# A change to a kernel

A Trainium2 kernel in raw Bass. Each change is traced through the code before it is run; then its result is given, and at the end why.

## The inputs

From the reference program:

~~~python
D_MODEL = 2048
BATCH = 1
SEQ = 512
DEPTH = 1
CTX_LEN = 256
GRID_W = 64
MIX_W = 2 * D_MODEL
SSD_W = MIX_W // 2
SSD_HEADS = 32
SSD_HEAD_DIM = SSD_W // SSD_HEADS
SSD_GROUPS = 8
SSD_STATE = 128
SSD_CHUNK = 128
CONV_W = 5
MLP_W = MIX_W - SSD_W
MLP_GROUPS = 16
MLP_GROUP_DIM = MLP_W // MLP_GROUPS
MLP_CHUNK = 128
GN = SSD_GROUPS * SSD_STATE
XBC_W = SSD_W + 2 * GN
DT_W = 2 * SSD_HEADS
IN_W = XBC_W + DT_W + SSD_W + 3 * MLP_W
EPS = 1e-6
HEAD_DIM = 128
SB_HEADS = D_MODEL // (2 * HEAD_DIM)
RET_HEADS = D_MODEL // (2 * HEAD_DIM)
SB_WIDTH = SB_HEADS * HEAD_DIM
RET_WIDTH = RET_HEADS * HEAD_DIM
MIX_WIDTH = SB_WIDTH + RET_WIDTH
IN_WIDTH = 4 * SB_WIDTH + 4 * RET_WIDTH
Q_BLOCK = 128
RET_CHUNK = 128
ROPE_BASE = 10000.0
_drawn_inputs = setup_inputs
def setup_inputs(seed=0):
    out = dict(first_inputs(seed))
    for name, value in second_inputs(seed + 1).items():
        if name != "x":
            out[name + "_2"] = value
    return out
def setup_inputs(seed=0):
    import zlib
    import numpy as np
    out = dict(_drawn_inputs(seed))
    spreads = {}
    factors = {'ctx': 6.051,
     'c_ctx': 6.034,
     'b_ada': 4.282,
     'g_post': 3.134,
     'conv_b': 8.0,
     'd_skip': 5.066,
     'g_ssd': 4.557,
     'g_v': 8.0,
     'b_s': 5.276,
     'g_mlp': 4.682,
     'norm_gain_2': 4.261,
     'sb_q_gain_2': 8.0,
     'sb_k_gain_2': 8.0,
     'ret_norm_gain_2': 8.0}
    for name, (base, spread) in spreads.items():
        noise = np.random.default_rng([zlib.crc32(name.encode()), seed]).standard_normal(out[name].shape)
        drawn = base * np.exp(spread * noise) if base else spread * noise
        out[name] = __import__('jax').numpy.asarray(drawn.astype(out[name].dtype))
    for name, factor in factors.items():
        out[name] = (out[name] * factor).astype(out[name].dtype)
    return out
~~~

## The kernel

This version passes the check below. Parts that the changes do not touch are left out, as marked.

~~~python
from collections import deque
import numpy as np
import concourse.bass as bass
from concourse import mybir
F32 = mybir.dt.float32
F32R = mybir.dt.float32r
ALU = mybir.AluOpType
ACT = mybir.ActivationFunctionType
AXX = mybir.AxisListType.X
EPS = 1e-6
KB = 1024
PAR = {}
_at = 0
for _n, _w in (("conv_w", 160), ("conv_b", 32), ("c", 32), ("g_pre", 16), ("b_ada", 32), ("d_skip", 16),
               ("g_ssd", 16), ("g_v", 16), ("g_mlp", 16), ("ng2", 16), ("b_ada2", 32), ("qg", 1), ("kg", 1),
               ("rg", 8), ("c2", 16), ("dt_bias", 64), ("a_log", 64)):
    PAR[_n] = (_at, _at + _w)
    _at += _w
NPAR = _at
CST = {}
_at = 0
for _n, _w in (("ident", 128), ("ones", 128), ("onesd", 128), ("triF", 128), ("triB", 128), ("triS", 128),
               ("maskL", 128), ("mhalf", 1), ("fold", 64), ("fold4", 2)):
    CST[_n] = (_at, _at + _w)
    _at += _w
NCST = _at
class Queue:
    def __init__(self, name, sem):
        self.name, self.sem, self.n, self.items, self.seen = name, sem, 0, [], {}
    def wait(self, tokens):
        for t in tokens:
            if t is None:
                continue
            if isinstance(t, list):
                self.wait(t)
                continue
            sem, v = t
            if self.seen.get(id(sem), 0) < v:
                self.seen[id(sem)] = v
                self.items.append(("wait", sem, v))
    def go(self, fn, waits=(), sig=True):
        self.wait(waits)
        if sig:
            self.n += 1
            self.items.append(("op", fn, self.sem, 1))
            return (self.sem, self.n)
        self.items.append(("op", fn, None, 0))
        return None
    def now(self):
        return (self.sem, self.n)
    def emit(self, h):
        for it in self.items:
            if it[0] == "wait":
                h.wait_ge(it[1], it[2])
            else:
                ins = it[1](h)
                if it[2] is not None:
                    ins.then_inc(it[2], it[3])
class DSem:
    def __init__(self, sem):
        self.sem, self.n = sem, 0
    def dma(self, q, out, in_, waits=()):
        q.wait(waits)
        self.n += 16
        q.items.append(("op", lambda h: h.dma_start(out, in_), self.sem, 16))
        return (self.sem, self.n)
class Slots:
    def __init__(self, aps, sems=None, first=()):
        self.aps, self.sems = aps, sems
        self.free = [list(first) for _ in aps]
        self.idle = deque(range(len(aps)))
    def take(self):
        i = self.idle.popleft()
        return i, self.aps[i], self.free[i]
    def give(self, i, tokens):
        self.free[i] = tokens
        self.idle.append(i)
def build(nc, I, out):
    sems = {}
    def sem(name):
        sems[name] = nc.alloc_semaphore(name)
        return sems[name]
    pe, dve, act, pool, sp = (Queue(n, sem("s_" + n)) for n in ("pe", "dve", "act", "pool", "sp"))
    def ds(name):
        return DSem(sem("d_" + name))
    BASE = 16 * KB + 128
    def at(name, off, shape, dt=F32):
        n = 4
        for s in shape[1:]:
            n *= s
        assert off + n <= 206 * KB, (name, off, n)
        return nc.alloc_sbuf_tensor_at(name, shape, dt, offset=BASE + int(off))[:]
    def mem(name, shape, off, dt=F32):
        n = 4
        for s in shape[1:]:
            n *= s
        return at(name, off, shape, dt), off + (n + 31) // 32 * 32
    def TT(q, o, a, b, op, *w):
        return q.go(lambda h: h.tensor_tensor(o, a, b, op), w)
    def TS(q, o, a, s1, s2, op0, op1, *w):
        if op1 is None:
            return q.go(lambda h: h.tensor_scalar(o, a, s1, None, op0), w)
        return q.go(lambda h: h.tensor_scalar(o, a, s1, s2, op0, op1), w)
    def STT(o, a, s, b, op0, op1, *w):
        return dve.go(lambda h: h.scalar_tensor_tensor(out=o, in0=a, scalar=s, in1=b, op0=op0, op1=op1), w)
    def POW(o, *w):
        mh = C("mhalf")[0:o.shape[0], :].to_broadcast(list(o.shape))
        return pool.go(lambda h: h.tensor_tensor(o, o, mh, ALU.pow), w)
    def CP(o, a, *w):
        return dve.go(lambda h: h.tensor_copy(o, a), w)
    def AC(o, a, f, *w, scale=1.0, bias=None, acc=None):
        kw = {"scale": scale}
        if bias is not None:
            kw["bias"] = bias
        if acc is not None:
            kw["accum_out"] = acc
        return act.go(lambda h: h.activation(o, a, f, **kw), w)
    def MM(o, l, r, start, stop, *w, sig=False, chk=False):
        return pe.go(lambda h: h.matmul(o, l, r, start=start, stop=stop, skip_group_check=chk), w, sig)
    def TR(o, a, idn, *w, sig=False):
        return pe.go(lambda h: h.transpose(o, a, idn), w, sig)
    HH = at("HH", 0, [128, 16, 512], F32R)
    HL = at("HL", 32 * KB, [128, 16, 512], F32R)
    CH = at("CH", 64 * KB, [128, 16, 256], F32R)
    CL = at("CL", 80 * KB, [128, 16, 256], F32R)
    RAW = [at(f"RAW{i}", (96 + 4 * i) * KB, [128, 1024]) for i in range(3)]
    WH = [at(f"WH{i}", (108 + 4 * i) * KB, [128, 1024], F32R) for i in range(4)]
    WL = [at(f"WL{i}", (124 + 4 * i) * KB, [128, 1024], F32R) for i in range(4)]
    par, o = mem("par", [128, NPAR], 140 * KB)
    cst, o = mem("cst", [128, NCST], o)
    small, o = mem("small", [128, 640], o)
    WA = (o + 31) // 32 * 32
    VA = 64 * KB
    PB = [nc.alloc_psum_tensor(f"PB{i}", [128, 512], F32)[:] for i in range(8)]
    bankfree = [[] for _ in range(8)]
    owner = [None] * 8
    class Banks:
        def __init__(self, ids):
            self.idle = deque(ids)
            for i in ids:
                owner[i] = self
        def take(self):
            b = self.idle.popleft()
            return b, PB[b], bankfree[b]
    def drop(b, *tokens):
        bankfree[b] = list(tokens)
        owner[b].idle.append(b)
    def P(name, i=0, n=None):
        a, b = PAR[name]
        return par[:, a + i:(b if n is None else a + i + n)]
    def C(name):
        a, b = CST[name]
        return cst[:, a:b]
    ident, ones, onesd = C("ident"), C("ones"), C("onesd")
    s_at = [0]
    def sm(n):
        a = s_at[0]
        s_at[0] += n
        assert s_at[0] <= 640
        return small[:, a:a + n]
    def dram(name, shape):
        return nc.dram_tensor(name, shape, F32, kind="Internal").ap()
    S1 = dram("S1", [32, 128, 768])
    ZS = dram("ZS", [16, 128, 512])
    UZ = dram("UZ", [16, 128, 512])
    VT = dram("VT", [16, 128, 4, 128])
    R1 = dram("R1", [64, 512])
    R2 = dram("R2", [64, 512])
    SY = dram("SY", [32, 128, 512])
    GT = dram("GT", [2, 128, 2048])
    d_par, d_cst = ds("par"), ds("cst")
    t_par = d_par.dma(pool, par, I["par"])
    t_cst = d_cst.dma(pool, cst, I["cst"])
    raw_sem = [ds(f"raw{i}") for i in range(3)]
    raw_free = [[] for _ in range(3)]
    hl_free = [[] for _ in range(4)]
    class Weights:
        def __init__(self):
            self.src, self.made, self.used, self.tok = [], 0, 0, {}
        def make(self):
            u = self.made
            i, r = u % 4, u % 3
            self.made += 1
            t = raw_sem[r].dma(sp, RAW[r], self.src[u], [raw_free[r]])
            a = AC(WH[i], RAW[r], ACT.Copy, t, hl_free[i])
            b = TT(dve, WL[i], RAW[r], WH[i].bitcast(F32), ALU.subtract, t, a, hl_free[i])
            raw_free[r] = [a, b]
            hl_free[i] = []
            self.tok[u] = [a, b]
        def get(self):
            u = self.used
            self.used += 1
            while self.made < min(len(self.src), u + 3):
                self.make()
            return u % 4, self.tok.pop(u)
    W = Weights()
    sc = sm(32)
    t_sc = AC(sc, P("c"), ACT.Silu, t_par)
    sc2 = sm(16)
    t_sc2 = AC(sc2, P("c2"), ACT.Silu, t_par)
    scv = sc.rearrange("p (t j) -> p t j", j=2)
    XN = at("XN", 0, [128, 16, 512])
    XC = at("XC", VA, [128, 16, 256])
    scs = at("scs", WA + 42 * KB, [128, 16, 4], F32R)
    scd = at("scd", WA + 42 * KB + 256, [128, 16, 4])
    t_scs = [AC(scs[:, :, 0:2], scv, ACT.Copy, t_sc)]
    t_scs.append(TT(dve, scs[:, :, 2:4], scv, scs[:, :, 0:2].bitcast(F32), ALU.subtract, t_scs))
    t_scd = dve.go(lambda h: h.memset(scd, 0.0))
    t_scd = CP(scd[:, :, 0:2], scv, t_scd, t_sc)
    au = [at(f"aus{j}", (32 + 4 * j) * KB, [128, 1024]) for j in range(8)]
    au += [at(f"aus{8 + j}", (80 + 4 * j) * KB, [128, 1024]) for j in range(4)]
    auslot = Slots(au + RAW, [ds(f"aus{j}") for j in range(12)] + raw_sem)
    given_up = {}
    xs = [at(f"xs{i}", WA + 8 * KB * i, [128, 2048]) for i in range(3)]
    junk = at("junk", WA + 24 * KB, [128, 2048])
    rowb = [at(f"rowb{i}", WA + 32 * KB + 2 * KB * i, [128, 512]) for i in range(2)]
    hf = [at(f"hf{i}", WA + 36 * KB + 3 * KB * i, [128, 768]) for i in range(2)]
    xs_sem = [ds(f"xs{i}") for i in range(3)]
    xs_free = [[], [], []]
    ss = sm(8)
    rr = sm(8)
    epsc = sm(1)
    t_eps = dve.go(lambda h: h.memset(epsc, EPS))
    nb_rows = Banks([0, 1])
    nb_tr = Banks([2, 3, 4, 5])
    last_xn = []
    def norm_tile(i):
        s = i % 3
        src = I["x"][0, i * 128:(i + 1) * 128, :] if i < 4 else I["ctx"][0, (i - 4) * 128:(i - 3) * 128, :]
        t = xs_sem[s].dma(pool, xs[s], src, [xs_free[s]])
        a = AC(junk, xs[s], ACT.Square, t, act.now(), acc=ss[:, i:i + 1])
        b = TS(pool, rr[:, i:i + 1], ss[:, i:i + 1], 1.0 / 2048, EPS, ALU.mult, ALU.add, a)
        b = POW(rr[:, i:i + 1], b)
        c = TS(dve, xs[s], xs[s], rr[:, i:i + 1], None, ALU.mult, None, b, a)
        for q in range(4):
            n, bank, w = nb_tr.take()
            for j in range(4):
                t = 4 * q + j
                tk = TR(bank[:, j * 128:(j + 1) * 128], xs[s][:, t * 128:(t + 1) * 128], ident,
                        c, t_cst, w, sig=(j == 3))
            dst = XN[:, 4 * q:4 * q + 4, i * 128:(i + 1) * 128] if i < 4 else \
                XC[:, 4 * q:4 * q + 4, (i - 4) * 128:(i - 3) * 128]
            srcp = bank.rearrange("p (t k) -> p t k", t=4)
            e = CP(dst, srcp, tk) if q % 2 else AC(dst, srcp, ACT.Copy, tk)
            drop(n, e)
            last_xn.append(e)
        xs_free[s] = [tk]
    mod = sm(64)
    modv = mod.rearrange("p (t j) -> p t j", j=2)
    Am = sm(32)
    Amv = Am.rearrange("p (t j) -> p t j", j=2)
    hf_free = [[], []]
    t_h = []
    W.src += [I["w_in_t"][u] for u in range(192)]
    def modulate(p, w_mod):
        g = slice(4 * p, 4 * p + 4)
        t_A = STT(Amv[:, g, :], modv[:, 16 + 4 * p:20 + 4 * p, :], 1.0,
                  P("g_pre", 4 * p, 4).unsqueeze(2).to_broadcast([128, 4, 2]), ALU.add, ALU.mult, w_mod, t_par)
        for t in range(4 * p, 4 * p + 4):
            b = hf[t % 2]
            a1 = TS(dve, b[:, 0:512], XN[:, t, :], Amv[:, t, 0:1], modv[:, t, 0:1], ALU.mult, ALU.add,
                    t_A, last_xn, hf_free[t % 2])
            a2 = TS(pool, b[:, 512:768], XC[:, t, :], Amv[:, t, 1:2], modv[:, t, 1:2], ALU.mult, ALU.add,
                    t_A, last_xn, hf_free[t % 2])
            h1 = AC(HH[:, t, :], b[:, 0:512], ACT.Copy, a1)
            h2 = AC(CH[:, t, :], b[:, 512:768], ACT.Copy, a2)
            l1 = TT(dve, HL[:, t, :], b[:, 0:512], HH[:, t, :].bitcast(F32), ALU.subtract, h1,
                    given_up[2 * p + t % 4 // 2])
            l2 = TT(pool, CL[:, t, :], b[:, 512:768], CH[:, t, :].bitcast(F32), ALU.subtract, h2, given_up[8 + p])
            hf_free[t % 2] = [h1, h2, l1, l2]
            t_h.append([h1, h2, l1, l2])
    col_bank = PB[7]
    rows_free = [[], []]
    t_mod = []
    nsplit = 0
    ahead = deque()
    order = [nb * 8 + kk for nb in (0, 4, 1, 5, 2, 6, 3, 7) for kk in range(8)]
    leaving = set()
    def give_place(i, tokens):
        if i in leaving:
            given_up[i] = tokens
        else:
            auslot.give(i, tokens)
    def leave(p):
        for j in (2 * p, 2 * p + 1, 8 + p):
            leaving.add(j)
            if j in auslot.idle:
                auslot.idle.remove(j)
                given_up[j] = auslot.free[j]
    def load_ahead():
        while order and auslot.idle:
            i, buf, w = auslot.take()
            ahead.append((i, buf, auslot.sems[i].dma(sp, buf, I["w_ada_s"][order.pop(0)], [w])))
    for step_, nb in enumerate((0, 4, 1, 5, 2, 6, 3, 7)):
        n, bank, w = nb_rows.take()
        if step_ in (2, 3, 5, 6):
            leave({2: 0, 3: 1, 5: 2, 6: 3}[step_])
        for kk in range(8):
            load_ahead()
            i, buf, t = ahead.popleft()
            if kk in (1, 4, 7):
                for j in range(2):
                    tk = MM(bank[0:4, :], scd[:, 2 * kk + j, :], buf[:, j * 512:(j + 1) * 512],
                            False, kk == 7 and j == 1, t, t_scd, w, sig=(j == 1))
                give_place(i, [tk])
            else:
                q = nsplit % 4
                nsplit += 1
                a = AC(WH[q], buf, ACT.Copy, t, hl_free[q])
                b = TT(dve, WL[q], buf, WH[q].bitcast(F32), ALU.subtract, t, a, hl_free[q])
                give_place(i, [a, b])
                for j in range(2):
                    for m, part in enumerate((WH, WL)):
                        tk = MM(bank[0:4, :], scs[:, 2 * kk + j, :], part[q][:, j * 512:(j + 1) * 512],
                                kk == 0 and j == 0 and m == 0, False, a, b, t_scs, w, sig=(j == 1 and m == 1))
                hl_free[q] = [tk]
        e = CP(rowb[nb % 2][0:4, :], bank[0:4, :], tk, rows_free[nb % 2])
        drop(n, e)
        if step_ < 3:
            norm_tile(2 * step_)
            norm_tile(2 * step_ + 1)
        if step_ == 2:
            for j in range(6):
                auslot.aps.append(xs[j // 2][:, (j % 2) * 1024:(j % 2) * 1024 + 1024])
                auslot.sems.append(ds(f"aux{j}"))
                auslot.free.append([])
                auslot.give(15 + j, xs_free[j // 2])
        for j in range(4):
            col = (nb * 4 + j) * 2
            tk = MM(col_bank[:, col:col + 2], rowb[nb % 2][0:4, j * 128:(j + 1) * 128], C("fold4")[0:4, :],
                    True, True, e, t_cst, sig=(j == 3))
        rows_free[nb % 2] = [tk]
        a = TT(dve, modv[:, 4 * nb:4 * nb + 4, :], col_bank[:, 8 * nb:8 * nb + 8].rearrange("p (t j) -> p t j", j=2),
               P("b_ada", 4 * nb, 4).unsqueeze(2).to_broadcast([128, 4, 2]), ALU.add, tk, t_par)
        t_mod.append(a)
        if step_ in (3, 4, 6, 7):
            p = {3: 0, 4: 1, 6: 2, 7: 3}[step_]
            if step_ == 7:
                for j in range(3):
                    raw_free[j] = auslot.free[12 + j]
                while len(W.tok) < 3:
                    W.make()
            modulate(p, t_mod)
    bankfree[7] = [a]
    def t_unit(i, wt, k4, banks, hw, ctxb=None, ctw=None):
        wh = WH[i].rearrange("p (t c) -> p t c", t=4)
        wl = WL[i].rearrange("p (t c) -> p t c", t=4)
        for tt in range(4):
            t = 4 * k4 + tt
            for m in range(2):
                st = t == 0
                en = t == 15
                lh, ll = wh[:, tt, m * 128:(m + 1) * 128], wl[:, tt, m * 128:(m + 1) * 128]
                w = [wt, hw(t)]
                MM(banks[m], lh, HH[:, t, :], st, False, w)
                if ctxb is not None:
                    cb = ctxb[:, m * 256:(m + 1) * 256]
                    MM(cb, lh, CH[:, t, :], st and m == 0, False, ctw, chk=True)
                    MM(cb, lh, CL[:, t, :], False, False, chk=True)
                MM(banks[m], lh, HL[:, t, :], False, False)
                last = tt == 3 and m == 1
                tk = MM(banks[m], ll, HH[:, t, :], False, en, sig=last)
                if ctxb is not None:
                    tk = MM(cb, ll, CH[:, t, :], False, en, chk=True, sig=last)
        return tk
    def v_unit(i, wt, k4, banks, hw):
        wh = WH[i].rearrange("p (t c) -> p t c", t=4)
        wl = WL[i].rearrange("p (t c) -> p t c", t=4)
        for tt in range(4):
            t = 4 * k4 + tt
            for k in range(4):
                ob = banks[k // 2][:, (k % 2) * 256:(k % 2) * 256 + 256]
                st = t == 0 and k % 2 == 0
                en = t == 15
                xh, xl = HH[:, t, k * 128:(k + 1) * 128], HL[:, t, k * 128:(k + 1) * 128]
                MM(ob, xh, wh[:, tt, :], st, False, wt, hw(t), chk=True)
                MM(ob, xh, wl[:, tt, :], False, False, chk=True)
                tk = MM(ob, xl, wh[:, tt, :], False, en, chk=True, sig=(tt == 3 and k == 3))
        return tk
    def o_unit(i, wt, k2, nk, banks, hw):
        wh = WH[i].rearrange("p (t c) -> p t c", t=2)
        wl = WL[i].rearrange("p (t c) -> p t c", t=2)
        for tt in range(2):
            t = 2 * k2 + tt
            for k in range(4):
                xh, xl = HH[:, t, k * 128:(k + 1) * 128], HL[:, t, k * 128:(k + 1) * 128]
                MM(banks[k], xh, wh[:, tt, :], t == 0, False, wt, hw(t))
                MM(banks[k], xh, wl[:, tt, :], False, False)
                tk = MM(banks[k], xl, wh[:, tt, :], False, t == nk - 1, sig=(tt == 1 and k == 3))
        return tk
    hw1 = lambda t: t_h[t]
    o = WA
    zp, zc, ca, so = [], [], [], []
    for i in range(2):
        x_, o = mem(f"zp{i}", [128, 8, 68], o)
        zp.append(x_)
        x_, o = mem(f"zc{i}", [128, 260], o)
        zc.append(x_)
        x_, o = mem(f"ca{i}", [128, 768], o)
        ca.append(x_)
        x_, o = mem(f"so{i}", [128, 768], o)
        so.append(x_)
    AU = [None, None]
    ada_at = o
# ... lines 405 to 407 left out
    BR, GR = [None, None], [None, None]
# ... lines 409 to 416 left out
    zero_tok = []
    prev = [pe.now(), t_h[15]]
    for i in range(2):
        zero_tok.append(dve.go(lambda h, i=i: h.memset(zp[i], 0.0), prev))
        zero_tok.append(dve.go(lambda h, i=i: h.memset(zc[i], 0.0), prev))
    so_sem = [ds("so0"), ds("so1")]
    so_free, zp_free, ca_free = [[], []], [[], []], [[], []]
    nb6 = Banks([0, 1, 2, 3, 4, 5])
    S1tok = [None] * 32
    au_sem = [ds("au0"), ds("au1")]
    br_sem, gr_sem = [ds("br0"), ds("br1")], [ds("gr0"), ds("gr1")]
    ao_sem = [ds("ao0"), ds("ao1")]
    mod2 = sm(32)
    ada_state = {}
    def row_load(piece, q):
        j, sl, rw = q % 2, slice(q * 512, (q + 1) * 512), 0 if piece == 0 else 2
        f = [ada_state.get(("rows", j)), prev]
        t = [br_sem[j].dma(pool, BR[j], I["rows"][rw:rw + 1, sl].broadcast_to([128, 512]), f)]
        if piece == 0:
            t.append(gr_sem[j].dma(pool, GR[j], I["rows"][1:2, sl].broadcast_to([128, 512]), f))
        return t
    def ada_piece(piece):
        vec = scv[:, :, 0:1] if piece == 0 else sc2.unsqueeze(2)
        prev_acc = ada_state.get("free", [])
        for t in range(16):
            i = t % 2
            src = I["w_ada"][0, t * 128:(t + 1) * 128, 4096:6144] if piece == 0 else \
                I["w_ada_2"][0, t * 128:(t + 1) * 128, (piece - 1) * 2048:piece * 2048]
            tok = au_sem[i].dma(pool, AU[i], src, [ada_state.get(i), prev if piece == 0 and t < 2 else None])
            if t == 0:
                a = TS(dve, AACC, AU[i], vec[:, t, :], None, ALU.mult, None, tok, t_sc, t_sc2, prev_acc)
            else:
                a = STT(AACC, AU[i], vec[:, t, :], AACC, ALU.mult, ALU.add, tok, a)
            ada_state[i] = [a]
            yield
        if piece in (0, 3):
            rows = {0: row_load(piece, 0), 1: row_load(piece, 1)}
            yield
            for q in range(4):
                n, bank, w = ada_banks.take()
                tk = MM(bank, ones, AACC[:, q * 512:(q + 1) * 512], True, True, a, t_cst, w, sig=True)
                sl = slice(q * 512, (q + 1) * 512)
                j = q % 2
                e = TT(dve, aout[j], bank, BR[j], ALU.add, tk, rows[q], ada_state.get(("ao", j)))
                drop(n, e)
                if piece == 0:
                    e = TT(dve, aout[j], aout[j], GR[j], ALU.mult, e, rows[q])
                ada_state[("rows", j)] = [e]
                if q < 2:
                    rows[q + 2] = row_load(piece, q + 2)
                d = ao_sem[j].dma(pool, GT[0 if piece == 0 else 1, :, sl], aout[j], [e])
                ada_state[("ao", j)] = [d]
                ada_state.setdefault(("gt", piece), []).append(d)
                ada_state["free"] = [tk]
                yield
        else:
            n, bank, w = ada_banks.take()
            for j in range(16):
                tk = MM(bank[:, j:j + 1], AACC[:, j * 128:(j + 1) * 128], ones[:, 0:1], True, True,
                        a, t_cst, w, sig=(j == 15))
            m = 16 * (piece - 1)
            e = TT(dve, mod2[:, m:m + 16], bank[:, 0:16], P("b_ada2", m, 16), ALU.add, tk, t_par)
            drop(n, e)
            ada_state["free"] = [tk]
            ada_state[("m", piece)] = e
            yield
    ada_banks = Banks([6, 7])
    def ada_all():
        for piece in range(4):
            yield from ada_piece(piece)
    ada = ada_all()
    WD = at("WD", ada_at, [128, 16, 128], F32R)
    DT = ca[0]
    for b in range(16):
        with_ctx = b < 12
        tk3 = [nb6.take() for _ in range(3 if with_ctx else 2)]
        fw = [x[2] for x in tk3]
        for k4 in range(4):
            i, wt = W.get()
            tk = t_unit(i, wt + (fw if k4 == 0 else []), k4, [tk3[0][1], tk3[1][1]], hw1,
                        tk3[2][1] if with_ctx else None, None)
            hl_free[i] = [tk]
            next(ada, None)
            if k4 == 2:
                next(ada, None)
            if b == 15 and k4 == 1:
                for _ in ada:
                    pass
                t_wd = au_sem[1].dma(pool, AU[1][:, 0:1024], I["w_dt"], [ada_state[1]])
            if b == 15 and k4 == 3:
                rawd = AU[1][:, 0:1024].rearrange("p (t c) -> p t c", t=16)
                wd_h = AC(WD[:, :, 0:64], rawd, ACT.Copy, t_wd, ada_state[0])
                wd_l = TT(dve, WD[:, :, 64:128], rawd, WD[:, :, 0:64].bitcast(F32), ALU.subtract, wd_h)
        evs = []
        for m in range(2):
            j = m
            ct = 2 * b + m
            e1 = AC(zp[j][:, :, 2:66], tk3[m][1].rearrange("p (r c) -> p r c", r=8), ACT.Copy, tk, zp_free[j],
                    zero_tok)
            drop(tk3[m][0], e1)
            if with_ctx:
                e2 = AC(zc[j][:, 2:258], tk3[2][1][:, m * 256:(m + 1) * 256], ACT.Copy, tk)
                evs.append(e2)
            cw = P("conv_w", ct * 5, 5)
            cax = ca[j][:, 0:512].rearrange("p (r c) -> p r c", r=8)
            cac = ca[j][:, 512:768]
            a1 = TS(dve, cax, zp[j][:, :, 0:64], cw[:, 0:1], P("conv_b", ct, 1), ALU.mult, ALU.add, e1, t_par,
                    ca_free[j])
            a2 = None
            if with_ctx:
                a2 = TS(dve, cac, zc[j][:, 0:256], cw[:, 0:1], P("conv_b", ct, 1), ALU.mult, ALU.add, e2)
            for k in range(1, 5):
                a1 = STT(cax, zp[j][:, :, k:k + 64], cw[:, k:k + 1], cax, ALU.mult, ALU.add, a1)
                if with_ctx:
                    a2 = STT(cac, zc[j][:, k:k + 256], cw[:, k:k + 1], cac, ALU.mult, ALU.add, a2)
            zp_free[j] = [a1, a2]
            n = 768 if with_ctx else 512
            s = AC(so[j][:, 0:n], ca[j][:, 0:n], ACT.Silu, a1, a2, so_free[j])
            ca_free[j] = [s]
            S1tok[ct] = so_sem[j].dma(act, S1[ct][:, 0:n], so[j][:, 0:n], [s])
            so_free[j] = [S1tok[ct]]
        if with_ctx:
            drop(tk3[2][0], evs)
    nA, bA, wA_ = nb6.take()
    nB, bB, wB_ = nb6.take()
    for t in range(16):
        MM(bA, WD[:, t, :], HH[:, t, :], t == 0, False, wd_h, wd_l, wA_, wB_)
        MM(bA, WD[:, t, :], HL[:, t, :], False, t == 15)
        MM(bB[:, 0:256], WD[:, t, :], CH[:, t, :], t == 0, False)
        tk = MM(bB[:, 0:256], WD[:, t, :], CL[:, t, :], False, t == 15, sig=(t == 15))
    t_DT = [AC(DT[:, 0:512], bA, ACT.Copy, tk, ca_free[0]), AC(DT[:, 512:768], bB[:, 0:256], ACT.Copy, tk)]
    drop(nA, t_DT)
    drop(nB, t_DT)
    ctx_done = [pe.now()]
    o = VA
    dtv, o = mem("dtv", [128, 6, 64], o)
    acs, o = mem("acs", [128, 6, 64], o)
    etot, o = mem("etot", [128, 6, 64], o)
# ... lines 555 to 569 left out
    assert og <= o
    vbuf = at("vbuf", o, [128, 4, 256])
    ub, o = mem("ub", [128, 2, 512], o)
    evb = []
# ... lines 574 to 576 left out
    htmp, o = mem("htmp", [128, 256], o)
    assert o <= 96 * KB
    o = WA
    xT, o = mem("xT", [128, 2, 768], o)
    BT, o = mem("BT", [128, 768], o)
# ... lines 582 to 589 left out
    for i in range(2):
        x_, o = mem(f"bcb{i}", [128, 2, 4, 128], o)
        bcb.append(x_)
    ebc = at("ebc", o, [128, 2, 512])
    CBm, o = mem("CBm", [128, 2, 4, 128], o)
    Sst, o = mem("Sst", [128, 6, 512], o)
    Wm = [at(f"Wm{i}", o + 2 * KB * i, [128, 4, 128]) for i in range(2)]
    yt = []
    for i in range(3):
        x_, o = mem(f"yt{i}", [128, 512], o)
        yt.append(x_)
    zb = sgt_z = None
    if o + 2 * KB <= 206 * KB:
        zb, o = mem("zb", [128, 512], o)
    ysum, ysb, vss = sm(64), sm(64), sm(32)
    ra, rb, rv = sm(4), sm(4), sm(4)
    ev = Slots(evb, [ds(f"ev{i}") for i in range(4)], ctx_done)
    vb_sem = [ds("vb0"), ds("vb1")]
    d_r1, d_r2 = ds("r1"), ds("r2")
    d_x, d_B, d_C = [ds("xT0"), ds("xT1")], ds("BT"), ds("CT")
    d_bc, d_ebc, d_z, d_y = [ds("bc0"), ds("bc1")], [ds("ebc0"), ds("ebc1")], ds("zb"), ds("yo")
    d_g = [ds(f"g{n_}") for n_ in "vwb"]
    VTtok, ZStok, SYtok = [None] * 16, [None] * 16, [None] * 32
    xo = Banks([0, 1, 2, 3])
    hb = Banks([4, 5, 6, 7])
    S = {}
    wa_before = [pe.now(), dve.now(), act.now(), pool.now(), so_free, ada_state[("ao", 0)], ada_state[("ao", 1)]]
    def mean_pow(dst, src, w):
        a = dve.go(lambda h: h.tensor_reduce(dst, src, AXX, ALU.add), w)
        a = TS(pool, dst, dst, 1.0 / 2048, EPS, ALU.mult, ALU.add, a)
        return POW(dst, a)
    def square_sum(src_sq, dst, col, e):
        n, bk, w = hb.take()
        for k in range(4):
            tk = MM(bk[:, k:k + 1], src_sq[:, k * 128:(k + 1) * 128], ones[:, 0:1], True, True, e, w, sig=(k == 3))
        a = CP(dst.rearrange("p (k t) -> p k t", k=4)[:, :, col], bk[:, 0:4], tk)
        drop(n, a)
        return tk, a
    def scans():
        n, bk, w = hb.take()
        for k in range(6):
            tk = MM(bk[:, k * 64:(k + 1) * 64], DT[:, k * 128:(k + 1) * 128], C("fold"), True, True,
                    t_DT, t_cst, w, sig=(k == 5))
        t = TT(dve, dtx, bk[:, 0:384].rearrange("p (k c) -> p k c", k=6),
               P("dt_bias").unsqueeze(1).to_broadcast([128, 6, 64]), ALU.add, tk, ctx_done, t_par)
        drop(n, t)
        wa_done = [tk, wa_before]
        t1 = AC(sp_u, dtx, ACT.Abs, t, ctx_done)
        e1 = AC(sp_u, sp_u, ACT.Exp, t1, scale=-1.0)
        e2 = AC(eA, P("a_log"), ACT.Exp, t_par, ctx_done)
        a = TS(dve, sp_s, sp_u, 2.0, None, ALU.add, None, e1)
        a = dve.go(lambda h: h.reciprocal(sp_s, sp_s), [a])
        a = TT(dve, sp_s, sp_s, sp_u, ALU.mult, a)
        b_ = TT(dve, sp_u, sp_s, sp_s, ALU.mult, a)
        a = TS(dve, sp_q, sp_u, 1.0 / 17, None, ALU.mult, None, b_)
        for k in (15, 13, 11, 9, 7, 5, 3):
            a = STT(sp_q, sp_q, 1.0 / k, sp_u, ALU.add, ALU.mult, a)
        a = STT(sp_q, sp_q, 1.0, sp_s, ALU.add, ALU.mult, a)
        c_ = TS(dve, dtx, dtx, 0.0, None, ALU.max, None, t1)
        t_dt = STT(dtv, sp_q, 2.0, dtx, ALU.mult, ALU.add, a, c_)
        av = sp_s
        t_av = STT(av, dtv, -1.0, eA.unsqueeze(1).to_broadcast([128, 6, 64]), ALU.mult, ALU.mult, t_dt, e2)
        yield
        yield
        yield
        n, bk, w = hb.take()
        MM(bk[:, 0:192].rearrange("p (k c) -> p k c", k=6), C("triF"), av[:, :, 0:32], True, True, t_av, w, t_cst)
        tk = MM(bk[:, 192:384].rearrange("p (k c) -> p k c", k=6), C("triB"), av[:, :, 32:64], True, True, sig=True)
        n2, bk2, w = hb.take()
        tk2_ = MM(bk2[:, 0:384], ones, av.rearrange("p k c -> p (k c)"), True, True, w, sig=True)
        CP(acs[:, :, 0:32], bk[:, 0:192].rearrange("p (k c) -> p k c", k=6), tk)
        t_acs = CP(acs[:, :, 32:64], bk[:, 192:384].rearrange("p (k c) -> p k c", k=6), tk)
# ... lines 662 to 673 left out
        e2 = AC(rowE[0:64, :], bk[0:64, :], ACT.Exp, tk)
# ... lines 675 to 682 left out
        def bc_load(g, c):
            j = c % 2
            r = [d_bc[j].dma(sp, bcb[j][:, d], R1[d * 32 + 4 * g:d * 32 + 4 * g + 4, c * 128:(c + 1) * 128]
                             .partition_broadcast(128), [f_bc[j], t_r1]) for d in range(2)]
            return r
        for g in range(8):
# ... lines 689 to 726 left out
            def xw_prep(c):
                j = c % 2
                tx_[c] = [TT(pool, xw[j][:, d].rearrange("p (h e) -> p h e", h=4),
                             xk[:, c].rearrange("p (h e) -> p h e", h=4),
                             wk[:, c, d * 32 + 4 * g:d * 32 + 4 * g + 4].unsqueeze(2).to_broadcast([128, 4, 64]),
                             ALU.mult, t_xk, t_wk, f_xw[j]) for d in range(2)]
            def state(c):
                j = c % 2
                n, bk, w = hb.take()
                tk = MM(bk, Bk[:, c, :], xw[j].rearrange("p d c -> p (d c)"), True, True, t_Bk, tx_[c], w, sig=True)
                f_xw[j] = [tk]
                e = AC(Sst[:, c, :], bk, ACT.Copy, tk, f_S, base)
                drop(n, e)
                t_S[c] = e
            def w_prep(c):
                j = c % 2
                ak = acs[:, c, :].rearrange("p (d h) -> p d h", d=2)[:, :, 4 * g:4 * g + 4].unsqueeze(3)\
                    .to_broadcast([128, 2, 4, 128])
                a = TT(dve, bcb[j], bcb[j], ak, ALU.subtract, tb_[c], t_acs)
                a = TS(dve, bcb[j], bcb[j], 0.0, None, ALU.min, None, a)
                return AC(bcb[j], bcb[j], ACT.Exp, a)
# ... lines 748 to 760 left out
            def diag(c):
                j = c % 2
                for h in range(4):
                    tk = MM(Y[h // 2][(h % 2) * 64:(h % 2) * 64 + 64, c * 128:(c + 1) * 128],
                            xk[:, c, h * 64:(h + 1) * 64], Wm[j][:, h, :], True, True, tW[c], w0, w1, sig=(h == 3))
                f_W[j] = [tk]
                return tk
# ... lines 768 to 781 left out
            Y = [Y0, Y1]
# ... lines 783 to 794 left out
            def recur(d, c, before, tb):
                sl = slice(d * 256, (d + 1) * 256)
                et = etot[:, c, d * 32 + 4 * g:d * 32 + 4 * g + 4].unsqueeze(2).to_broadcast([128, 4, 64])
                a = TT(pool, htmp.rearrange("p (h e) -> p h e", h=4),
                       Sst[:, before, sl].rearrange("p (h e) -> p h e", h=4), et, ALU.mult, tb, t_etot, pool.now())
                return TT(pool, Sst[:, c, sl], Sst[:, c, sl], htmp, ALU.add, a, t_S[c])
# ... lines 801 to 819 left out
            def e_load(pr):
                tb = []
                for hh in range(2):
                    hrow = 4 * g + 2 * pr + hh
                    tb.append(d_ebc[hh].dma(sp, ebc[hh * 64:(hh + 1) * 64, :, :],
                                            R2.rearrange("(d h) t -> h d t", d=2)[hrow].partition_broadcast(64),
                                            [f_CE, t_r2]))
                return tb
# ... lines 828 to 882 left out
        tk, a2 = square_sum(sgq, ysb, g, e)
# ... lines 884 to 886 left out
    def step(queue, n=1):
        for _ in range(n):
            if queue:
                try:
                    next(queue[0])
                except StopIteration:
                    queue.popleft()
    def drain(queue):
        while queue:
            step(queue)
    bg.append(scans())
    def x_block(unit, hw, steps=1):
        tk2 = [xo.take() for _ in range(2)]
        for k4 in range(4):
            i, wt = W.get()
            tk = unit(i, wt + ([x[2] for x in tk2] if k4 == 0 else []), k4, [x[1] for x in tk2], hw)
            hl_free[i] = [tk]
            step(bg, steps)
            step(bg2)
        return tk2, tk
    for b in range(8):
        tk2, tk = x_block(t_unit, hw1)
# ... lines 909 to 916 left out
        tk2, tk = x_block(v_unit, hw1)
# ... lines 918 to 933 left out
        tk2, tk = x_block(t_unit, hw1)
# ... lines 935 to 939 left out
        tk2, tk = x_block(t_unit, hw1)
# ... lines 941 to 951 left out
    O = at("O", VA, [128, 4, 2048])
# ... lines 953 to 962 left out
        for nb in range(4):
# ... lines 964 to 967 left out
    for nb in range(4):
# ... lines 969 to 971 left out
    def load_half(half, t):
        i, buf, w = ys.take()
        tt_ = ys.sems[i].dma(pool, buf, SY[16 * half + t], [w, SYtok[16 * half + t]])
        gcol = P("g_ssd" if half == 0 else "g_mlp", t, 1)
        a = AC(HH[:, t, :], buf, ACT.Copy, tt_, hfree[t], scale=gcol)
        b = STT(HL[:, t, :], buf, gcol, HH[:, t, :].bitcast(F32), ALU.mult, ALU.subtract, a)
        ys.give(i, [a, b])
        return [a, b]
# ... lines 980 to 984 left out
        for nb in range(4):
# ... lines 986 to 1054 left out
    XD = dram("XD", [4, 128, 2048])
# ... lines 1056 to 1067 left out
    COLS = [512, 384, 256, 128]
    OFF = [0, 512, 896, 1152]
# ... lines 1070 to 1086 left out
    F = {"E": [p4_done], "LN": [p4_done], "dec": [p4_done]}
# ... lines 1088 to 1090 left out
    def block2(unit):
        tk2 = [xo.take() for _ in range(2)]
        for k4 in range(4):
            i, wt = W.get()
            tk = unit(i, wt + ([x[2] for x in tk2] if k4 == 0 else []), k4, [x[1] for x in tk2], hw2)
            hl_free[i] = [tk]
            step(bg)
        return tk2, tk
    def proj2(dst, s, func):
        tk2, tk = block2(t_unit)
        es = []
        for m in range(2):
            e = AC(dst[s][:, m, :], tk2[m][1], func, tk, setfree[s])
            drop(tk2[m][0], e)
            es.append(e)
        return es
    def projv(s):
        tk2, tk = block2(v_unit)
        es = []
        for h in range(2):
            e = AC(Vr[s][:, 2 * h:2 * h + 2, :], tk2[h][1].rearrange("p (k c) -> p k c", k=2), ACT.Copy, tk, setfree[s])
            drop(tk2[h][0], e)
            es.append(e)
        return es
    def col_rms(sq, toks):
        n, bk, w = hb.take()
        N = len(sq)
        for j in range(N):
            for k in range(4):
                tk = MM(bk[:, 4 * j + k:4 * j + k + 1], sq[j][:, k * 128:(k + 1) * 128], ones[:, 0:1], True, True,
                        toks[j], w, sig=(k == 3 and j == N - 1))
        e = TS(dve, rc[:, 0:4 * N], bk[:, 0:4 * N], 1.0 / 128, EPS, ALU.mult, ALU.add, tk, F.get("rc"))
        drop(n, e)
        return POW(rc[:, 0:4 * N], e), tk
    def spread(j, t_r):
        n, bk, w = hb.take()
        for k in range(4):
            tk = MM(bk[:, k * 128:(k + 1) * 128], rc[:, 4 * j + k:4 * j + k + 1].to_broadcast([128, 128]), ident,
                    True, True, t_r, w, sig=(k == 3))
        return n, bk, tk
# ... lines 1131 to 1220 left out
        to, ts = [], []
# ... lines 1222 to 1287 left out
    for nb in range(4):
# ... lines 1289 to 1292 left out
        for kk in range(8):
# ... lines 1294 to 1323 left out
        SYtok.append(d)
    sp.wait([SYtok, t_xd, S1tok, ZStok, VTtok, S["rows"]])
    with nc.Block() as block:
        @block.tensor
        def _(h):
            pe.emit(h)
        @block.vector
        def _(h):
            dve.emit(h)
        @block.scalar
        def _(h):
            act.emit(h)
        @block.gpsimd
        def _(h):
            pool.emit(h)
        @block.sync
        def _(h):
            sp.emit(h)
def tables():
    i = np.arange(128)
    c = np.zeros((128, NCST), np.float32)
    def put(name, v):
        a, b = CST[name]
        c[:v.shape[0], a:b] = v
# ... lines 1348 to 1355 left out
    put("fold", np.tile(np.eye(64), (2, 1)))
    put("fold4", np.tile(np.eye(2), (2, 1)))
# ... lines 1358 to 1367 left out
def kernel(**inputs):
# ... lines 1369 to 1386 left out
    def pack(w, t, c):
        k, n = w.shape
        return w.reshape(k // (128 * t), t, 128, n // c, c).transpose(3, 0, 2, 1, 4).reshape(-1, 128, t * c)
# ... lines 1390 to 1406 left out
    ins, aps = {}, {}
    for name, a in arrays.items():
        a = np.ascontiguousarray(a)
        ins[f"in_{name}"] = a
        aps[name] = nc.dram_tensor(f"in_{name}", a.shape, mybir.dt.from_np(a.dtype), kind="ExternalInput").ap()
    out = nc.dram_tensor("out_0", (1, 512, 2048), F32, kind="ExternalOutput").ap()
# ... lines 1413 to 1416 left out
~~~

## The check

Each version is built for the chip and then run in the instruction-level simulator with its race detector on. The run must end, and the outputs must be finite and agree with the reference within bounds. A version can fail by a data race, a semaphore race, a deadlock, NaN or inf, wrong values, a read of memory that it has not written, or a refusal by the build. The simulator fills memory that was never written with NaN and refuses most reads of bytes that still belong to an earlier tile. The race detector takes semaphore waits and drains, with what follows from them, as order. Queue order serves between TensorE's matmuls and transposes, except in the row-tile case below; on another engine it does not order a compute instruction's write after an earlier compute instruction's read, whatever the distance. It also counts as data races, when nothing orders them, two engines on one PSUM bank and 32-partition quadrant, reads included; two matmuls from different row tiles of one tiling mode into one bank and quadrant; and two Pool instructions in which different Q7 cores both read or both write the same 16 partitions, the cores being counted from each operand's start partition. A wait on an engine's compute instruction covers its earlier compute instructions. Most reads of SBUF or PSUM bytes last written under another tensor's name are refused, padding included.

## Change 1, to the kernel above

~~~diff
--- before.py
+++ after.py
@@ -224,20 +224,27 @@
     nb_rows = Banks([0, 1])
     nb_tr = Banks([2, 3, 4, 5])
     last_xn = []
-    def norm_tile(i):
+    dg = [at(f"dg{i}", WA + 43 * KB + 512 * i, [128, 128]) for i in range(3)]
+    t_rr = {}
+    t_x = {}
+    def x_load(q, i):
+        src = I["x"][0, i * 128:(i + 1) * 128, :] if i < 4 else I["ctx"][0, (i - 4) * 128:(i - 3) * 128, :]
+        t_x[i] = xs_sem[i % 3].dma(q, xs[i % 3], src, [xs_free[i % 3]])
+    def norm_sum(i):
         s = i % 3
-        src = I["x"][0, i * 128:(i + 1) * 128, :] if i < 4 else I["ctx"][0, (i - 4) * 128:(i - 3) * 128, :]
-        t = xs_sem[s].dma(pool, xs[s], src, [xs_free[s]])
+        t = t_x[i]
         a = AC(junk, xs[s], ACT.Square, t, act.now(), acc=ss[:, i:i + 1])
         b = TS(pool, rr[:, i:i + 1], ss[:, i:i + 1], 1.0 / 2048, EPS, ALU.mult, ALU.add, a)
-        b = POW(rr[:, i:i + 1], b)
-        c = TS(dve, xs[s], xs[s], rr[:, i:i + 1], None, ALU.mult, None, b, a)
+        t_rr[i] = [POW(rr[:, i:i + 1], b), t]
+    def norm_turn(i):
+        s = i % 3
+        c = TS(dve, dg[s], ident, rr[:, i:i + 1], None, ALU.mult, None, t_rr[i], xs_free[s], t_cst)
         for q in range(4):
             n, bank, w = nb_tr.take()
             for j in range(4):
                 t = 4 * q + j
-                tk = TR(bank[:, j * 128:(j + 1) * 128], xs[s][:, t * 128:(t + 1) * 128], ident,
-                        c, t_cst, w, sig=(j == 3))
+                tk = MM(bank[:, j * 128:(j + 1) * 128], xs[s][:, t * 128:(t + 1) * 128], dg[s], True, True,
+                        c, w, sig=(j == 3))
             dst = XN[:, 4 * q:4 * q + 4, i * 128:(i + 1) * 128] if i < 4 else \
                 XC[:, 4 * q:4 * q + 4, (i - 4) * 128:(i - 3) * 128]
             srcp = bank.rearrange("p (t k) -> p t k", t=4)
@@ -245,6 +252,8 @@
             drop(n, e)
             last_xn.append(e)
         xs_free[s] = [tk]
+        if i < 3:
+            x_load(pool, i + 3)
     mod = sm(64)
     modv = mod.rearrange("p (t j) -> p t j", j=2)
     Am = sm(32)
@@ -256,25 +265,35 @@
         g = slice(4 * p, 4 * p + 4)
         t_A = STT(Amv[:, g, :], modv[:, 16 + 4 * p:20 + 4 * p, :], 1.0,
                   P("g_pre", 4 * p, 4).unsqueeze(2).to_broadcast([128, 4, 2]), ALU.add, ALU.mult, w_mod, t_par)
-        for t in range(4 * p, 4 * p + 4):
-            b = hf[t % 2]
-            a1 = TS(dve, b[:, 0:512], XN[:, t, :], Amv[:, t, 0:1], modv[:, t, 0:1], ALU.mult, ALU.add,
-                    t_A, last_xn, hf_free[t % 2])
-            a2 = TS(pool, b[:, 512:768], XC[:, t, :], Amv[:, t, 1:2], modv[:, t, 1:2], ALU.mult, ALU.add,
-                    t_A, last_xn, hf_free[t % 2])
-            h1 = AC(HH[:, t, :], b[:, 0:512], ACT.Copy, a1)
-            h2 = AC(CH[:, t, :], b[:, 512:768], ACT.Copy, a2)
-            l1 = TT(dve, HL[:, t, :], b[:, 0:512], HH[:, t, :].bitcast(F32), ALU.subtract, h1,
-                    given_up[2 * p + t % 4 // 2])
-            l2 = TT(pool, CL[:, t, :], b[:, 512:768], CH[:, t, :].bitcast(F32), ALU.subtract, h2, given_up[8 + p])
-            hf_free[t % 2] = [h1, h2, l1, l2]
-            t_h.append([h1, h2, l1, l2])
+        hd = {}
+        for t in range(4 * p, 4 * p + 5):
+            if t < 4 * p + 4:
+                b = hf[t % 2]
+                a1 = TS(dve, b[:, 0:512], XN[:, t, :], Amv[:, t, 0:1], modv[:, t, 0:1], ALU.mult, ALU.add,
+                        t_A, last_xn, hf_free[t % 2])
+                a2 = TS(pool, b[:, 512:768], XC[:, t, :], Amv[:, t, 1:2], modv[:, t, 1:2], ALU.mult, ALU.add,
+                        t_A, last_xn, hf_free[t % 2])
+                hd[t] = [AC(HH[:, t, :], b[:, 0:512], ACT.Copy, a1), AC(CH[:, t, :], b[:, 512:768], ACT.Copy, a2)]
+            if t > 4 * p:
+                v = t - 1
+                b, (h1, h2) = hf[v % 2], hd[v]
+                l1 = TT(dve, HL[:, v, :], b[:, 0:512], HH[:, v, :].bitcast(F32), ALU.subtract, h1,
+                        given_up[2 * p + v % 4 // 2])
+                l2 = TT(pool, CL[:, v, :], b[:, 512:768], CH[:, v, :].bitcast(F32), ALU.subtract, h2,
+                        given_up[8 + p])
+                hf_free[v % 2] = [h1, h2, l1, l2]
+                t_h.append([h1, h2, l1, l2])
+            yield
+    mods = deque()
     col_bank = PB[7]
     rows_free = [[], []]
     t_mod = []
     nsplit = 0
     ahead = deque()
     order = [nb * 8 + kk for nb in (0, 4, 1, 5, 2, 6, 3, 7) for kk in range(8)]
+    def mod_step():
+        if mods and next(mods[0], "end") == "end":
+            mods.popleft()
     leaving = set()
     def give_place(i, tokens):
         if i in leaving:
@@ -291,12 +310,32 @@
         while order and auslot.idle:
             i, buf, w = auslot.take()
             ahead.append((i, buf, auslot.sems[i].dma(sp, buf, I["w_ada_s"][order.pop(0)], [w])))
+            if len(order) in (62, 59, 56):
+                x_load(sp, {62: 0, 59: 1, 56: 2}[len(order)])
+    def finish(nb, n, bank, tk):
+        rb = rowb[nb % 2][0:4, :]
+        e = CP(rb, bank[0:4, :], tk, rows_free[nb % 2])
+        drop(n, e)
+        for j in range(4):
+            col = (nb * 4 + j) * 2
+            tk = MM(col_bank[:, col:col + 2], rb[:, j * 128:(j + 1) * 128], C("fold4")[0:4, :],
+                    True, True, e, t_cst, sig=(j == 3))
+        rows_free[nb % 2] = [tk]
+        return TT(dve, modv[:, 4 * nb:4 * nb + 4, :],
+                  col_bank[:, 8 * nb:8 * nb + 8].rearrange("p (t j) -> p t j", j=2),
+                  P("b_ada", 4 * nb, 4).unsqueeze(2).to_broadcast([128, 4, 2]), ALU.add, tk, t_par)
+    SUMS = {(0, 2): 0, (0, 3): 1, (0, 5): 2, (1, 2): 3, (1, 5): 4, (2, 3): 5}
+    TURNS = {(0, 6): 0, (1, 0): 1, (1, 6): 2, (2, 0): 3, (2, 6): 4, (3, 1): 5}
+    pending = None
     for step_, nb in enumerate((0, 4, 1, 5, 2, 6, 3, 7)):
         n, bank, w = nb_rows.take()
-        if step_ in (2, 3, 5, 6):
-            leave({2: 0, 3: 1, 5: 2, 6: 3}[step_])
+        for p in {2: (0, 1), 4: (2,), 5: (3,)}.get(step_, ()):
+            leave(p)
         for kk in range(8):
             load_ahead()
+            mod_step()
+            if (step_, kk) in SUMS:
+                norm_sum(SUMS[(step_, kk)])
             i, buf, t = ahead.popleft()
             if kk in (1, 4, 7):
                 for j in range(2):
@@ -314,34 +353,31 @@
                         tk = MM(bank[0:4, :], scs[:, 2 * kk + j, :], part[q][:, j * 512:(j + 1) * 512],
                                 kk == 0 and j == 0 and m == 0, False, a, b, t_scs, w, sig=(j == 1 and m == 1))
                 hl_free[q] = [tk]
-        e = CP(rowb[nb % 2][0:4, :], bank[0:4, :], tk, rows_free[nb % 2])
-        drop(n, e)
-        if step_ < 3:
-            norm_tile(2 * step_)
-            norm_tile(2 * step_ + 1)
-        if step_ == 2:
-            for j in range(6):
-                auslot.aps.append(xs[j // 2][:, (j % 2) * 1024:(j % 2) * 1024 + 1024])
-                auslot.sems.append(ds(f"aux{j}"))
-                auslot.free.append([])
-                auslot.give(15 + j, xs_free[j // 2])
-        for j in range(4):
-            col = (nb * 4 + j) * 2
-            tk = MM(col_bank[:, col:col + 2], rowb[nb % 2][0:4, j * 128:(j + 1) * 128], C("fold4")[0:4, :],
-                    True, True, e, t_cst, sig=(j == 3))
-        rows_free[nb % 2] = [tk]
-        a = TT(dve, modv[:, 4 * nb:4 * nb + 4, :], col_bank[:, 8 * nb:8 * nb + 8].rearrange("p (t j) -> p t j", j=2),
-               P("b_ada", 4 * nb, 4).unsqueeze(2).to_broadcast([128, 4, 2]), ALU.add, tk, t_par)
-        t_mod.append(a)
-        if step_ in (3, 4, 6, 7):
-            p = {3: 0, 4: 1, 6: 2, 7: 3}[step_]
-            if step_ == 7:
-                for j in range(3):
-                    raw_free[j] = auslot.free[12 + j]
-                while len(W.tok) < 3:
-                    W.make()
-            modulate(p, t_mod)
-    bankfree[7] = [a]
+            if (step_, kk) in TURNS:
+                norm_turn(TURNS[(step_, kk)])
+            if (step_, kk) == (3, 1):
+                for j in range(6):
+                    auslot.aps.append(xs[j // 2][:, (j % 2) * 1024:(j % 2) * 1024 + 1024])
+                    auslot.sems.append(ds(f"aux{j}"))
+                    auslot.free.append([])
+                    auslot.give(15 + j, xs_free[j // 2])
+            if kk == 3 and pending:
+                t_mod.append(finish(*pending))
+                if step_ == 4:
+                    mods.append(modulate(0, t_mod))
+                    mods.append(modulate(1, t_mod))
+                if step_ == 6:
+                    mods.append(modulate(2, t_mod))
+        pending = (nb, n, bank, tk)
+    for j in range(3):
+        raw_free[j] = auslot.free[12 + j]
+    for _ in range(3):
+        W.make()
+    t_mod.append(finish(*pending))
+    bankfree[7] = [t_mod[-1]]
+    mods.append(modulate(3, t_mod))
+    while mods:
+        mod_step()
     def t_unit(i, wt, k4, banks, hw, ctxb=None, ctw=None):
         wh = WH[i].rearrange("p (t c) -> p t c", t=4)
         wl = WL[i].rearrange("p (t c) -> p t c", t=4)
@@ -507,7 +543,7 @@
                 rawd = AU[1][:, 0:1024].rearrange("p (t c) -> p t c", t=16)
                 wd_h = AC(WD[:, :, 0:64], rawd, ACT.Copy, t_wd, ada_state[0])
                 wd_l = TT(dve, WD[:, :, 64:128], rawd, WD[:, :, 0:64].bitcast(F32), ALU.subtract, wd_h)
-        evs = []
+        evs, e12 = [], []
         for m in range(2):
             j = m
             ct = 2 * b + m
@@ -517,6 +553,14 @@
             if with_ctx:
                 e2 = AC(zc[j][:, 2:258], tk3[2][1][:, m * 256:(m + 1) * 256], ACT.Copy, tk)
                 evs.append(e2)
+            e12.append((e1, e2 if with_ctx else None))
+        if with_ctx:
+            drop(tk3[2][0], evs)
+        t_conv = []
+        for m in range(2):
+            j = m
+            ct = 2 * b + m
+            e1, e2 = e12[m]
             cw = P("conv_w", ct * 5, 5)
             cax = ca[j][:, 0:512].rearrange("p (r c) -> p r c", r=8)
             cac = ca[j][:, 512:768]
@@ -530,13 +574,15 @@
                 if with_ctx:
                     a2 = STT(cac, zc[j][:, k:k + 256], cw[:, k:k + 1], cac, ALU.mult, ALU.add, a2)
             zp_free[j] = [a1, a2]
+            t_conv.append([a1, a2])
+        for m in range(2):
+            j = m
+            ct = 2 * b + m
             n = 768 if with_ctx else 512
-            s = AC(so[j][:, 0:n], ca[j][:, 0:n], ACT.Silu, a1, a2, so_free[j])
+            s = AC(so[j][:, 0:n], ca[j][:, 0:n], ACT.Silu, t_conv[m], so_free[j])
             ca_free[j] = [s]
             S1tok[ct] = so_sem[j].dma(act, S1[ct][:, 0:n], so[j][:, 0:n], [s])
             so_free[j] = [S1tok[ct]]
-        if with_ctx:
-            drop(tk3[2][0], evs)
     nA, bA, wA_ = nb6.take()
     nB, bB, wB_ = nb6.take()
     for t in range(16):
~~~

### Trace

1. Hunks.
- H1: `norm_tile` splits into `x_load`, `norm_sum`, `norm_turn`. New `dg[0..2]`. The transposes become matmuls against `dg[s]` into `nb_tr` banks 2-5. Touches `xs_sem`, `xs_free`.
- H2: `x_load(pool, i + 3)` ends `norm_turn`.
- H3: `modulate` becomes a generator; `l1`, `l2` lag one t.
- H3 too: `mod_step`.
- H4: `x_load(sp, 0..2)` inside `load_ahead`; `finish` (rowb, `col_bank` = PB[7], modv); SUMS, TURNS; earlier `leave`.
- H5: `finish` deferred to kk 3 of the next step; aux slots given at (3,1); `W.make` three times after the loop.
- H6, H7, H8: the conv block splits into three loops; the ctx bank `drop` moves up.

2. `dg` placement. `scd` spans WA+42K+256 to +512; `dg` spans WA+43K to WA+44.5K. NPAR is 538 words (2152, padded 2176 B). NCST is 963 words (3852, padded 3872 B). `small` is 2560 B. WA = 143360+8608 = 151968. The end is 151968+45568 = 197536, under 210944. `c` writes all of `dg[s]` before the matmuls read it. Rewrite in turn i+3 waits `xs_free[s]` = last matmul of turn i. Later users of those bytes (`ada_at` region, lines left out) wait `prev`, whose `pe.now()` covers the matmul reads.

3. Arithmetic. `MM(bank[:, j*128...], xs block, dg[s])` gives out[f,k] = xs[k,f]·rr[k], the scaled transpose. fp32 operands in SBUF, 128 columns. Each matmul starts its own group and nothing accumulates, so the cleared bits are harmless. `c` waits `t_rr[i]`, which holds the DMA token, so the xs read is ordered.

4. x loads. At (0,0) `load_ahead` takes 15 idle slots: len(order) runs 63 to 49, meeting 62, 59, 56 once each. `t_x[0..2]` exist before (0,2). `t_x[3]` is made at turn 0 (0,6), used at (1,2); `t_x[4]` at (1,0), used at (1,5); `t_x[5]` at (1,6), used at (2,3). Each turn follows its sum. The reload waits `xs_free[s]`: matmul ← `c` ← POW ← Square, so both readers are done. `xs_sem[s]` reaches 16, then 32, with the second DMA issued only after the first was waited on. One semaphore is now raised by an SP DMA and then a Pool DMA; the Trainium skill, "DMA: Bandwidth & Descriptors", asks that a semaphore be 0 at first DMA use and waited in multiples of 16, and both hold. Whether the builder restricts mixing queues is not printed.

5. Build-time slots. Unit u = 8·step+kk; unit u≥15 reuses the slot of u−15. At step 2 start, unit 30 is not loaded and slot 0 is idle. `leave(0), leave(1)` removes slots 0,1,8,2,3,9; slot 0 goes to `given_up` at once. Units 16-29 sit in slots 1-14. Returning slots: 4,5,6,7,10,11,12,13,14, nine in circulation, so `ahead` never empties. `given_up` 1,2,3 fill in step 2, 8 and 9 at units 23, 24. Aux slots 15-20 join at unit 25, after turns 3,4,5 set `xs_free`. Assignment: 30:4, 31:5, 32:6, 33:7, 34:10, 35-40:15-20, 41:11, 42:12, 43:13, 44:14, 45:4, 46:5. `leave(2)` at unit 32: slot 5 (unit 31) is idle and given up, so 46 is corrected; slot 4 was retaken at kk of unit 31 for unit 45, given up at (5,5); slot 10 at (4,2). `modulate(2)` starts (6,4): keys present. `leave(3)` at unit 40: slots 6, 7 hold units 46, 47, slot 11 unit 41; all given up long before the end. After the loop every unit is consumed, so `auslot.free[12..14]` hold final tokens.

6. Generators. Each needs 6 `mod_step` calls. Modulate 0 and 1 run (4,4) to (5,7); modulate 2 runs (6,4) to (7,1); modulate 3 after the loop. `t_h` stays in order 0..15. `t_mod` at (4,3) holds nb 0,4,1,5, which p=0,1 need; at (6,3) nb 2,6 are added; at the end 3,7. `last_xn` is complete from (3,1). `hf[t%2]` at t waits `hf_free` set by `l(t-2)` in trip t−1; across generators the fifth trip sets it. No wait points forward in a queue, since tokens exist only after emission.

7. `nb_rows`: step s takes its bank before step s−1's is dropped at kk 3; step s+1 takes it after. Two banks suffice. `rowb[nb % 2]`: `CP` waits `rows_free`.

8. PSUM bank 7. Does `finish` n's PE write to `col_bank` follow `finish` n−1's VectorE read of it? The matmuls wait `e`, a VectorE `CP` issued after the previous `TT`. A wait covers the engine's earlier instructions, so the read is ordered. The `TT` waits `tk`. `bankfree[7]` is the last `TT`.

9. `W.make` after the loop. `AC(WH[i], ...)` waits `hl_free[i]` from the last splits (nsplit 40, all four set); i = 0,1,2. `W.made` = 3, `W.get` behaves as before. The RAW DMAs wait `raw_free`.

10. Conv loops, `zc[j]`. `e2 = AC(zc[j]..., tk)` carries no `zp_free` wait itself; `e1` just before it on ScalarE waits `zp_free[j]` = [a1, a2] of block b−1, and that queue wait precedes `e2`. Closed.

11. Conv loops, `ca[j][:, 512:768]`. `a2` waits only `e2`; `a1` ahead on VectorE waits `ca_free[j]`, the Silu of block b−1. Closed. `so[j]` waits `so_free[j]`. `drop(tk3[2][0], evs)` holds both `e2`. Bank order in `nb6` is unchanged: m0, m1, ctx.

12. Aliases XN/HH. `AC(HH[:, t])` overwrites XN[:, t] after `a1` read it; `CH[:, t]` after `a2`. `HL[:, v]` is 2 KiB at 32K+2K·v, au slot v//2 = 2p + v%4//2. `CL[:, v]` is slot 8+v//4. The `given_up` tokens are the last readers. Closed.

13. `prev = [pe.now(), t_h[15]]` guards WA reuse. xs/aux slots: readers are PE directly or ScalarE/VectorE splits feeding PE; covered. `junk` was last written by the Square at (2,3), covered by `h1` of t=15. `hf[0]` readers (t=14) precede t=15 on all three engines. `rowb` readers are PE.

14. `nb_tr` banks against engines. Each bank is read by one evacuation, `drop(n, e)`, and the first matmul waits `w`. Banks 0-5 pass to `nb6` with `bankfree` kept. Evacuations into XN (0-32K) and XC (64-80K) meet no au slot. `junk`: successive Squares wait `act.now()`. `ss`, `rr` columns are distinct per i; Pool TS then POW is chained.

15. Deadlock. `x_load(pool, i+3)` blocks the Pool queue on turn i's matmuls, which need POW i and other work, all emitted earlier. SP loads of x wait nothing. Every wait names an earlier-emitted instruction, so emission order is a valid schedule.

16. Weighing. No certain fault was found. The riskiest new accesses are the aux and `given_up` reuse, closed by `auslot.give(15 + j, xs_free[j // 2])` and `given_up[...]`, and the deferred read of bank 7, closed by the wait on `e`. A residual risk is `xs_sem` shared between SP and Pool DMAs, ordered through `xs_free`. The version is expected to pass.

Verdict before the run: it passes the check (chance of passing: 77 in 100).

### Result

The version failed with a data race.

~~~text
RaceCondition: Single-core race (core 0)
READ(cst_65) without proper synchronization with prior op WRITE(cst_65) that updates d_cst to 16, but this READ only waited on d_cst >= 0. The prior op is SDMA packets on SWDGE queue 0 (qPoolDynamic) engines 0,1,2,3,4,5,6,7,8,9,10,11,12,13,14,15 (#1 on engine 0).
Prior Instruction I-23390 :  PL DMACopy out=[dt.float32@cst_65_set:[[963, 128], [1, 963]]] in=[dt.float32@in_cst_set:[[963, 128], [1, 963]]] queue=qPoolDynamic mode=Copy oob_is_err=True cce_op=AluOpType.bypass single_packet=False ant_dge_precooked=False  update:S[d_cst]+=16
Current Instruction I-23394 :  PL TensorTensor wait:S[s_pool]>=1 out=[dt.float32@small_66_set+56:[[640, 128], [1, 1]]] in=[dt.float32@small_66_set+56:[[640, 128], [1, 1]], dt.float32@cst_65_set+896:[[963, 128], [1, 1]]] op=AluOpType.pow  update:S[s_pool]++1
~~~

## Trying a fix

The message's write is `t_cst`'s DMA, which takes `d_cst` to 16. Its read is a Pool `pow` of column 56 of `small`, after 32 + 16 + 8 columns: `rr[:, 0:1]`. Operand `cst_65` + 896 is `C("mhalf")`, 7 x 128. So it is `POW` in `norm_sum(0)`, which waits only on `b`, `s_pool` 1; `d_cst` >= 0 means no wait. Before the change the x load followed the constants' DMA on the Pool queue, so its completion, reached through the Square, very likely served as order. `x_load(sp, ...)` moved it to another queue and removed that. Pool must wait on `t_cst` before its first `pow`; this call is that place, and later Pool reads inherit it. The other changed readers of constants, `dg` and `finish`, already wait on `t_cst`.

~~~diff
--- before.py
+++ after.py
@@ -236,5 +236,5 @@
         a = AC(junk, xs[s], ACT.Square, t, act.now(), acc=ss[:, i:i + 1])
         b = TS(pool, rr[:, i:i + 1], ss[:, i:i + 1], 1.0 / 2048, EPS, ALU.mult, ALU.add, a)
-        t_rr[i] = [POW(rr[:, i:i + 1], b), t]
+        t_rr[i] = [POW(rr[:, i:i + 1], b, t_cst), t]
     def norm_turn(i):
         s = i % 3
~~~

The added wait raises Pool's `d_cst` count to 16 before it reads `mhalf`, so the reported pair is ordered, and later `POW` calls follow in the same queue. The constants' DMA is issued earlier and waits on nothing, so no cycle arises, and no memory is added. What remains is a fault that this early stop hid, most likely in the shared `xs_sem` or the reused slots; their waits look complete, so passing is likely. Chance of passing: 85 in 100.

The patched version stopped with an error in the simulator.

~~~text
RuntimeError: Attempt to update semaphore #122 d_xs0 in software dma but it must start at 0 and instead its value is 16
~~~

### A second try, on top of the first

The run shows that the first fault is gone and that another one, which it hid, now appears. The change loads x tiles 0 to 2 from SP and tiles 3 to 5 from Pool, but `x_load` picks `xs_sem[i % 3]` for both. `x_load(sp, 0)` raises `d_xs0` to 16; `x_load(pool, 3)` at the end of `norm_turn(0)` is then its first software DMA, and the message says such a semaphore must start at 0, not 16. Tiles 4 and 5 would meet the same on `xs_sem[1]` and `xs_sem[2]`. A repair must give each kind of DMA its own semaphore. One per tile does that; moving the reloads to SP would put their waits ahead of weight loads. No other printed semaphore is mixed: `raw_sem` and the `aus` and `aux` ones serve SP, `au_sem` Pool.

~~~diff
--- before.py
+++ after.py
@@ -216,5 +216,5 @@
     rowb = [at(f"rowb{i}", WA + 32 * KB + 2 * KB * i, [128, 512]) for i in range(2)]
     hf = [at(f"hf{i}", WA + 36 * KB + 3 * KB * i, [128, 768]) for i in range(2)]
-    xs_sem = [ds(f"xs{i}") for i in range(3)]
+    xs_sem = [ds(f"xs{i}") for i in range(6)]
     xs_free = [[], [], []]
     ss = sm(8)
@@ -230,5 +230,5 @@
     def x_load(q, i):
         src = I["x"][0, i * 128:(i + 1) * 128, :] if i < 4 else I["ctx"][0, (i - 4) * 128:(i - 3) * 128, :]
-        t_x[i] = xs_sem[i % 3].dma(q, xs[i % 3], src, [xs_free[i % 3]])
+        t_x[i] = xs_sem[i].dma(q, xs[i % 3], src, [xs_free[i % 3]])
     def norm_sum(i):
         s = i % 3
~~~

Each tile's semaphore is now raised once, from 0 to 16, by one queue, and `norm_sum(i)` waits on that very token, so the refusal cannot recur at tiles 3 to 5. Reloads still wait on `xs_free`. Three semaphores are added; `d_xs0` is #122 of 256 and the later printed ones number a few dozen, so they likely fit. A further hidden fault in the reordered slots or the conv loops is the main risk, and a modest one. Chance of passing: 84 in 100.

The patched version passed the check.

The pass confirms the two patches together: the `t_cst` wait orders the `mhalf` read, and six semaphores let SP and Pool each start from 0. No run tested the queue-order reading alone, and the patched version was not run on a chip. The patch cures both faults; it costs three semaphores and no part of the change. "A repair must give each kind of DMA its own semaphore" is too strong: reloading from SP, which the try itself weighs, would likely serve too.

## Why change 1 failed

A read of DMA-written bytes is ordered through a completion semaphore at its full count. The Trainium skill, "DMA: Bandwidth & Descriptors", states that all 16 engines post a SWDGE increment, each landing only after that engine's earlier writes. The Pool-queue wait for `xs[0]` therefore likely covered `cst` before the change; this was not run in isolation. A chip is exposed too, since `POW` could read a stale exponent if `cst` lands late (not run).

The second fault has its own rule, from the second message: a semaphore must be at 0 when a software DMA first raises it. The same page asks for 0 at first DMA use. SP's earlier use had already spent that start, and ordering the reload through `xs_free` does not bring the count back.

The trace in hindsight. No step visited the second operand of `POW`. Step 14 says "Pool TS then POW is chained", which is true but orders only `rr`. The helper prints `mh = C("mhalf")...` and passes only `w`, so a read of `cst` without `t_cst` was visible.

Step 4 saw the queue move ("raised by an SP DMA and then a Pool DMA") and quoted the rule of a semaphore at 0, but held it to be met: it took SP's first use for Pool's as well. Step 16 named the shared `xs_sem` as a residual risk and set it aside as "ordered through `xs_free`". Order was not the matter; the count was, as the second message shows.

Step 15 noted "SP loads of x wait nothing" and used it only against deadlock. Neither step 4 nor step 15 asked what order the Pool-queue load behind `d_cst.dma(pool, cst, ...)` had supplied. Following the waits of `POW` at (0,2) backwards reaches `t_x[0]`, `t_par` and the first load of `w_ada_s`, never `t_cst`.

Step 6 is slightly off: nb 2 joins `t_mod` at (5,3), nb 6 at (6,3) and nb 3 at (7,3), and only nb 7 joins after the loop. Step 16's expectation of a pass was false: its list of risky accesses left out the read of `cst` in `POW`. The patched version mends both that read and the shared semaphore.

To carry over. When a load moves to another DMA queue, list every operand of the instructions downstream of it, constants read inside helpers included. Trace each one back to the completion semaphore of the DMA that wrote it, or to another wait that is itself ordered after all of that DMA's writes. Then check, for each semaphore the load uses, that it is at 0 when a software DMA first raises it.
